# Hybrid layer: gated linear attention, biased softmax attention, convolutional feed-forward

A Trainium2 kernel in Tile, and a series of changes to it. Each change is traced through the code, then its result is given.

`stream` walks a list of weight jobs; `fetch` loads raw weights on the sync queue, up to five jobs past the current one, and `prepare` splits each into a high and a low part so that `mm3` can form near-fp32 products in PSUM banks. Further steps are attached to the jobs: chunked gated linear attention in `gla_a` and `gla_b`, softmax attention with a relative bias in `att_a` to `att_c`, gates, output projection and a convolutional feed-forward. The last projection uses seven block products instead of eight; their summed weights T1 to T4 are built in DRAM by `weight_sums` on the GpSimd queue, and three activation operands are spilled to DRAM and read back by `refill`. Tiles share slots by tag (69 for `u`, eight PSUM banks), and tracked reads and writes of SBUF, PSUM and DRAM tiles order the engines and queues. `issue_after` adds only an issue order on one engine.

## The inputs

The reference program's inputs, by name, type and shape:

~~~text
x: float32 [1, 512, 1024]
rel_bias: float32 [32, 8]
norm_mix: float32 [1, 1024]
w_in: float32 [1, 1024, 6672]
w_lr_up: float32 [1, 16, 512]
b_forget: float32 [1, 512]
gla_out_norm: float32 [1, 1024]
w_branch_gla: float32 [1, 1024, 1024]
w_branch_moba: float32 [1, 512, 1024]
w_out: float32 [1, 1024, 1024]
norm_ffn: float32 [1, 1024]
w_up: float32 [1, 1024, 5632]
conv_w: float32 [1, 3, 5632]
conv_b: float32 [1, 5632]
w_down: float32 [1, 2816, 1024]
norm_final: float32 [1024]
~~~

## The kernel

This version passes the check below.

~~~python
import math
from contextlib import ExitStack
import concourse.bass as bass
import concourse.masks as masks
import concourse.mybir as mybir
F32 = mybir.dt.float32
F32R = mybir.dt.float32r
BF16 = mybir.dt.bfloat16
I32 = mybir.dt.int32
ACT = mybir.ActivationFunctionType
OP = mybir.AluOpType
P = 128
T = 512
NT = T // P
D = 1024
KD = D // P
GH, DK, DV, RANK = 4, 128, 256, 16
TAU = 16.0
MH, DH = 8, 64
FF = 2816
NF = FF // P
EPS = 1e-6
NEG = -1e30
BUCKETS, MAXDIST = 32, 128
C_QA, C_KA, C_VA, C_RA, C_LR = 0, 512, 1024, 2048, 3072
C_QB, C_KB, C_VB, C_G = 3088, 3600, 4112, 4624
V_GMIX, V_BF, V_GON, V_GFFN, V_CB, V_CW = 0, 8, 12, 20, 28, 72
V_N = V_CW + 3 * 2 * NF
N_U, N_WR, N_WS = 69, 5, 4
AHEAD, FETCH, N_IDLE, LAST, GLA_STEP = 3, 5, 36, 5, 2
NPR = NF // 2
HT = T // 2
WB = NPR * T
CHUNK = WB // 4
def hybrid_layer(tc, xT, x_nat, vecs, rel_bias, onehot, w_qa, w_t, w_lr, w_va, w_vb, w_lr_up,
                 w_gla, w_moba, w_out, w_up, w_down, g_fin, out):
    nc = tc.nc
    with ExitStack() as ctx:
        pool = lambda *a, **k: ctx.enter_context(tc.tile_pool(*a, **k))
        cst = pool(name="cst", bufs=1)
        wp = pool(name="wp", bufs=1)
        up = pool(name="up", bufs=1)
        sp = pool(name="sp", bufs=1)
        ps = pool(name="ps", bufs=1, space=bass.MemoryType.PSUM)
        dr = pool(name="dr", bufs=1, space=bass.MemoryType.DRAM)
        def U(name, dt=F32):
            return up.tile([P, T], dt, name=name, tag="u", bufs=N_U)
        def bank(name):
            return ps.tile([P, T], F32, name=name, tag="bank", bufs=8)
        def small(name, n=4):
            return sp.tile([P, n], F32, name=name, tag=f"small{n}", bufs=16)
        def split(hi, lo, src):
            return (nc.scalar.activation(hi, src, ACT.Copy).ins,
                    nc.vector.tensor_tensor(lo, src, hi.bitcast(F32), OP.subtract).ins)
        def pair(name, src):
            h, l = U(f"{name}_h", F32R), U(f"{name}_l", F32R)
            split(h, l, src)
            return h, l
        def mm3(o, a, b, start, stop):
            (ah, al), (bh, bl) = a, b
            nc.tensor.matmul(o, ah, bh, start=start, stop=False)
            nc.tensor.matmul(o, ah, bl, start=False, stop=False)
            nc.tensor.matmul(o, al, bh, start=False, stop=stop)
        def cut(t, sl):
            return t[0][:, sl], t[1][:, sl]
        jobs, loads = [], []
        do = lambda f, *a: (lambda: f(*a))
        def job(name, src, run, after=None):
            jobs.append([name, src, run, after or []])
        def fetch(j):
            name, src = jobs[j][:2]
            raw = wp.tile([P, 1024], F32, name=f"{name}_r", tag="wr", bufs=N_WR)
            if src.shape[1:] == (T,):
                raw = raw[:, 0:T]
            loads.append(nc.sync.dma_start(raw, src).ins)
            jobs[j][1] = raw
        def prepare(j):
            name, raw = jobs[j][:2]
            hi = wp.tile([P, 1024], F32R, name=f"{name}_h", tag="wh", bufs=N_WS)
            lo = wp.tile([P, 1024], F32R, name=f"{name}_l", tag="wl", bufs=N_WS)
            if raw.shape[1] == T:
                hi, lo = hi[:, 0:T], lo[:, 0:T]
            with tc.issue_after(start[0]), tc.issue_after(start[1]):
                split(hi, lo, raw)
            jobs[j][1] = (hi, lo)
        fetched, ready = 0, 0
        def ahead(n):
            nonlocal fetched, ready
            while fetched < min(n + FETCH, len(jobs)):
                fetch(fetched)
                fetched += 1
            while ready < min(n + AHEAD, len(jobs)):
                prepare(ready)
                ready += 1
        def stream():
            for n in range(len(jobs)):
                ahead(n + 1)
                jobs[n][2](jobs[n][1])
                for step in jobs[n][3]:
                    step()
        const = nc.const_aps.tensor(1.0, (P, P), BF16)
        idle = bank("idle")
        for _ in range(N_IDLE):
            nc.tensor.matmul(idle[:, 0:P], const, const, start=True, stop=True)
        warm = small("warm")
        nc.scalar.activation(warm, const[:, 0:NT], ACT.Exp)
        vec = cst.tile([P, V_N], F32, name="vec")
        xraw, wq, hT = [], [], []
        nc.scalar.dma_start(vec[:, 0:V_CB], vecs[:, 0:V_CB])
        for k in range(KD):
            xr, wr = U(f"xr{k}"), U(f"wqr{k}")
            nc.sync.dma_start(xr, xT[k])
            for c in ([bass.ts(0, T // 2), bass.ts(1, T // 2)] if k == 0 else [slice(0, T)]):
                nc.sync.dma_start(wr[:, c], w_qa[k][:, c])
            xraw.append(xr)
            wq.append(wr)
        nc.sync.dma_start(vec[:, V_CB:], vecs[:, V_CB:])
        rb = cst.tile([BUCKETS, MH], F32, name="rb")
        nc.sync.dma_start(rb, rel_bias)
        oh = U("oh")
        nc.sync.dma_start(oh[:BUCKETS, : 2 * P], onehot)
        lr_raw = cst.tile([P, KD, RANK], F32, name="lr_raw")
        nc.sync.dma_start(lr_raw, w_lr)
        wlu = U("wlu")
        nc.sync.dma_start(wlu, w_lr_up)
        xn = {}
        for i in range(NT):
            for half in range(2):
                xn[i, half] = U(f"xn{i}{half}")
                nc.sync.dma_start(xn[i, half], x_nat[bass.ts(i, P), bass.ts(half, T)])
        wqs = []
        for k in range(KD):
            g = vec[:, V_GMIX + k : V_GMIX + k + 1]
            h, l = U(f"hh{k}", F32R), U(f"hl{k}", F32R)
            wh, wl = U(f"wqh{k}", F32R), U(f"wql{k}", F32R)
            nc.scalar.activation(h, xraw[k], ACT.Copy, scale=g)
            if k == 0:
                with tc.manual_schedule(engines={mybir.EngineType.DVE}):
                    for n in range(2):
                        c = bass.ts(n, T // 2)
                        nc.vector.tensor_copy(wh[:, c], wq[k][:, c])
                        if n == 0:
                            nc.vector.scalar_tensor_tensor(l, xraw[k], g, h.bitcast(F32), OP.mult, OP.subtract)
                        nc.vector.tensor_tensor(wl[:, c], wq[k][:, c], wh[:, c].bitcast(F32), OP.subtract)
            else:
                nc.vector.scalar_tensor_tensor(l, xraw[k], g, h.bitcast(F32), OP.mult, OP.subtract)
                start = split(wh, wl, wq[k])
            hT.append((h, l))
            wqs.append((wh, wl))
        ident = cst.tile([P, P], F32, name="ident")
        masks.make_identity(nc, ident)
        ones = cst.tile([P, 1], F32, name="ones")
        nc.gpsimd.memset(ones, 1.0)
        mhalf = cst.tile([P, NT], F32, name="mhalf")
        nc.gpsimd.memset(mhalf, -0.5)
        chain = cst.tile([P, T], F32, name="chain")
        nc.gpsimd.memset(chain, 1.0)
        nc.gpsimd.memset(chain[:, 0:T:P], 0.0)
        causal = cst.tile([P, GH, P], F32, name="causal")
        nc.gpsimd.memset(causal, 1.0)
        nc.gpsimd.affine_select(causal, causal, pattern=[[0, GH], [1, P]], compare_op=OP.is_ge, fill=0.0, base=0,
                                channel_multiplier=-1)
        power = {}
        def rsqrt(name, ss, n, n_cols):
            r = small(name, n_cols)
            nc.vector.tensor_scalar(r, ss, 1.0 / n, EPS, OP.mult, OP.add)
            power[name] = nc.gpsimd.tensor_tensor(r, r, mhalf[:, :n_cols], OP.pow).ins
            return r
        def rms_col(name, sq):
            st = bank(f"{name}_st")
            for i in range(NT):
                nc.tensor.matmul(st[:, i : i + 1], sq[:, bass.ts(i, P)], ones, start=True, stop=True)
            return rsqrt(f"{name}_c", st[:, 0:NT], D, NT)
        def rms_row(name, col, row):
            b = bank(f"{name}_b")
            for i in range(NT):
                nc.tensor.matmul(b[:, bass.ts(i, P)], col[:, i : i + 1].broadcast_to([P, P]), ident,
                                 start=True, stop=True)
            nc.vector.tensor_copy(row, b)
        ss1 = small("ss1", 2 * NT)
        for i in range(NT):
            for half in range(2):
                j_ = U(f"jx{i}{half}")
                nc.scalar.activation(j_, xn[i, half], ACT.Square, accum_out=ss1[:, 2 * i + half : 2 * i + half + 1])
        qa_ps = [bank(f"qa{m}") for m in range(GH)]
        for k in range(KD):
            for m in range(GH):
                mm3(qa_ps[m], cut(wqs[k], bass.ts(m, P)), hT[k], k == 0, k == KD - 1)
        lr = cst.tile([P, KD, 2 * RANK], F32R, name="lr")
        with tc.issue_after(start[0]), tc.issue_after(start[1]):
            nc.scalar.activation(lr[:, :, 0:RANK], lr_raw, ACT.Copy)
            nc.vector.tensor_tensor(lr[:, :, RANK:], lr_raw, lr[:, :, 0:RANK].bitcast(F32), OP.subtract)
        lr_ps = bank("lr_ps")
        for k in range(KD):
            nc.tensor.matmul(lr_ps[: 2 * RANK, :], lr[:, k, :], hT[k][0], start=k == 0, stop=False)
            nc.tensor.matmul(lr_ps[: 2 * RANK, :], lr[:, k, :], hT[k][1], start=False, stop=k == KD - 1)
        rrow = cst.tile([P, T], F32, name="rrow")
        ssum = small("ssum")
        ss2v = ss1.rearrange("p (i h) -> p i h", h=2)
        nc.vector.tensor_tensor(ssum, ss2v[:, :, 0], ss2v[:, :, 1], OP.add)
        rcol = rsqrt("n1_c", ssum, D, NT)
        alr, wls = U("alr", F32R), U("wls", F32R)
        qa = {}
        def norm_row():
            rms_row("n1", rcol, rrow)
            R2 = 2 * RANK
            d = U("alr_d")
            nc.vector.tensor_tensor(d[:R2, :], lr_ps[:R2, :], rrow[:R2, :], OP.mult)
            nc.scalar.activation(alr[:R2, :], d[:R2, :], ACT.Copy)
            nc.vector.tensor_tensor(alr[R2 : 2 * R2, :], d[:R2, :], alr[:R2, :].bitcast(F32), OP.subtract)
            nc.scalar.activation(alr[2 * R2 :, :], alr[: 2 * R2, :].bitcast(F32), ACT.Copy)
            nc.scalar.activation(wls, wlu, ACT.Copy)
            nc.vector.tensor_tensor(wls[2 * R2 :, :], wlu[2 * R2 :, :], wls[2 * R2 :, :].bitcast(F32), OP.subtract)
            for m in range(GH):
                qa[m] = U(f"qaT{m}")
                nc.vector.scalar_tensor_tensor(qa[m], qa_ps[m], DK ** -0.5, rrow, OP.mult, OP.mult)
        FW = 3 * P
        fd = dr.tile([MH, P, FW], F32, name="fd")
        def bias_spread():
            bias_ps = bank("bias_ps")
            nc.tensor.matmul(bias_ps[:MH, : 2 * P], rb, oh[:BUCKETS, : 2 * P], start=True, stop=True)
            fb = cst.tile([MH, FW], F32, name="fb")
            nc.gpsimd.memset(fb, NEG)
            nc.vector.tensor_copy(fb[:, 0 : 2 * P], bias_ps[:MH, 0 : 2 * P])
            nc.gpsimd.dma_start(fd[:, 0, :], fb)
            for h in range(MH):
                nc.gpsimd.dma_start(fd[h, 1:, :], fd[h, 0:1, :].broadcast_to([P - 1, FW]))
        def t_job(name, src, tiles, nk, evac, after=None, before=None):
            def run(w):
                o = bank(name)
                for k in range(nk):
                    mm3(o, cut(w, bass.ts(k, P)), tiles[k], k == 0, k == nk - 1)
                for step in before or []:
                    step()
                evac(o)
            job(name, src, run, after)
        def n_jobs(name, w_src, evac, afters=None):
            n = KD // 2
            os_ = []
            for j in range(n):
                def run(w, j=j):
                    if j == 0:
                        os_.extend(bank(f"{name}{i}") for i in range(NT))
                    for s in range(2):
                        k = 2 * j + s
                        for i in range(NT):
                            mm3(os_[i], cut(hT[k], bass.ts(i, P)), cut(w, bass.ts(s, T)), k == 0, k == KD - 1)
                    if j == n - 1:
                        for i in range(NT):
                            evac(i, os_[i])
                job(f"{name}{j}", w_src[j], run, (afters or {}).get(j))
        qt, kt, qd, ke, dec, ex = {}, {}, {}, {}, {}, {}
        v3 = lambda t: t.rearrange("p (c i) -> p c i", c=NT)
        def decay(h):
            z = bank(f"z{h}")
            nc.tensor.matmul(z, wls[:, bass.ts(h, P)], alr, start=True, stop=True)
            bf = vec[:, V_BF + h : V_BF + h + 1]
            e, m, b = U(f"e{h}"), U(f"m{h}"), U(f"b{h}")
            nc.scalar.activation(e, z, ACT.Abs, bias=bf)
            nc.vector.tensor_scalar(m, z, bf, 0.0, OP.add, OP.min)
            nc.scalar.activation(e, e, ACT.Exp, scale=-1.0)
            nc.scalar.activation(e, e, ACT.Ln, bias=1.0)
            nc.vector.tensor_tensor(m, m, e, OP.subtract)
            nc.vector.tensor_tensor_scan(b, chain, m, 0.0, OP.mult, OP.add)
            b3 = v3(b)
            d1, d2 = U(f"d1{h}"), U(f"d2{h}")
            nc.vector.tensor_tensor(v3(d1), b3, b3[:, :, P // 2 - 1 : P // 2].broadcast_to([P, NT, P]), OP.subtract)
            nc.vector.tensor_tensor(v3(d2), b3[:, :, P - 1 : P].broadcast_to([P, NT, P]), b3, OP.subtract)
            eb, eq = U(f"eb{h}"), U(f"eq{h}")
            nc.scalar.activation(eb, b, ACT.Exp, scale=1.0 / TAU)
            nc.scalar.activation(eq, d1, ACT.Exp, scale=1.0 / TAU)
            nc.scalar.activation(d1, d1, ACT.Exp, scale=-1.0 / TAU)
            nc.scalar.activation(d2, d2, ACT.Exp, scale=1.0 / TAU)
            dc = small(f"dec{h}")
            nc.vector.tensor_copy(dc, eb[:, P - 1 : T : P])
            dec[h] = dc
            nc.vector.tensor_tensor(eq, eq, qa[h], OP.mult)
            nc.vector.tensor_tensor(eb, eb, qa[h], OP.mult)
            qt[h] = eq
            qd[h] = pair(f"qd{h}", eb)
            ex[h] = d1, d2
        kas = {}
        def ka_evac(h):
            def f(o):
                if h == 0:
                    norm_row()
                kas[h] = U(f"kaT{h}")
                nc.vector.tensor_tensor(kas[h], o, rrow, OP.mult)
            return f
        def keys(h):
            d1, d2 = ex[h]
            nc.vector.tensor_tensor(d1, d1, kas[h], OP.mult)
            nc.vector.tensor_tensor(d2, d2, kas[h], OP.mult)
            kt[h], ke[h] = d1, d2
        va = {}
        def va_evac(half):
            def f(i, o):
                h, l = U(f"vah{half}{i}", F32R), U(f"val{half}{i}", F32R)
                r = rcol[:, i : i + 1]
                nc.scalar.activation(h, o, ACT.Copy, scale=r)
                nc.vector.scalar_tensor_tensor(l, o, r, h.bitcast(F32), OP.mult, OP.subtract)
                va[half, i] = (h, l)
            return f
        B11, B12, B21, B22 = (w_down[b] for b in range(4))
        T1, T2, T3, T4 = (dr.tile([P, WB], F32, name=f"wsum{b}") for b in range(1, 5))
        sums_ = [(o, a, op, bass.ts(c, CHUNK))
                 for o, first_, second in ((T1, B11, B12), (T2, T1, B22), (T3, B12, B22), (T4, T2, B21))
                 for a, op in ((first_, None), (second, OP.add)) for c in range(WB // CHUNK)]
        def weight_sums(n, ins):
            for _ in range(min(n, len(sums_))):
                o, a, op, c = sums_.pop(0)
                with tc.issue_after(ins):
                    nc.gpsimd.dma_start(o[:, c], a[:, c], **({"accum_op": op} if op else {}))
        S = {}
        o_n, at, kes = {}, {}, {}
        def gla_a(c):
            tc_ = bass.ts(c, P)
            a_ps = bank(f"a_ps{c}")
            for h in range(GH):
                nc.tensor.matmul(a_ps[:, bass.ts(h, P)], kt[h][:, tc_], qt[h][:, tc_], start=True, stop=True)
            a = U(f"a{c}")
            nc.gpsimd.memset(a, 0.0)
            nc.vector.copy_predicated(a, causal.rearrange("p h i -> p (h i)").bitcast(I32), a_ps)
            at[c] = pair(f"at{c}", a)
            if c < NT - 1:
                ke_ps = bank(f"ke_ps{c}")
                for h in range(GH):
                    nc.tensor.transpose(ke_ps[:, bass.ts(h, P)], ke[h][:, tc_], ident)
                kes[c] = pair(f"ke{c}", ke_ps)
        def gla_b(c):
            tc_ = bass.ts(c, P)
            val = lambda h: cut(va[h // 2, c], bass.ts(h % 2, DV))
            if c < NT - 1:
                s_ps = [bank(f"s_ps{c}{i}") for i in range(2)]
                for h in range(GH):
                    mm3(s_ps[h // 2][:, bass.ts(h % 2, DV)], cut(kes[c], bass.ts(h, P)), val(h), True, True)
                for i in range(2):
                    s = U(f"s{c}{i}")
                    if c == 0:
                        nc.vector.tensor_copy(s, s_ps[i])
                    else:
                        for hh in range(2):
                            w_ = bass.ts(hh, DV)
                            nc.vector.scalar_tensor_tensor(s[:, w_], S[c, i][0][:, w_], dec[2 * i + hh][:, c : c + 1],
                                                           s_ps[i][:, w_], OP.mult, OP.add)
                    S[c + 1, i] = (s, pair(f"s{c}{i}", s))
            o_ps = [bank(f"o_ps{c}{i}") for i in range(2)]
            for h in range(GH):
                o = o_ps[h // 2][:, bass.ts(h % 2, DV)]
                mm3(o, cut(at[c], bass.ts(h, P)), val(h), True, c == 0)
                if c > 0:
                    mm3(o, cut(qd[h], tc_), cut(S[c, h // 2][1], bass.ts(h % 2, DV)), False, True)
            ss = small(f"ss{c}")
            for h in range(GH):
                junk = sp.tile([P, DV], F32, name=f"junk{c}{h}", tag="junk", bufs=2)
                nc.scalar.activation(junk, o_ps[h // 2][:, bass.ts(h % 2, DV)], ACT.Square, accum_out=ss[:, h : h + 1])
            r = rsqrt(f"ro{c}", ss, DV, GH)
            weight_sums(3 if c else 0, power[f"ro{c}"])
            for i in range(2):
                n_ = U(f"on{c}{i}")
                for hh in range(2):
                    nc.scalar.activation(n_[:, bass.ts(hh, DV)], o_ps[i][:, bass.ts(hh, DV)], ACT.Copy,
                                         scale=r[:, 2 * i + hh : 2 * i + hh + 1])
                o_n[c, i] = n_
        qs, ks, vb = {}, {}, {}
        def qb_evac(p):
            def f(o):
                d = U(f"qb{p}")
                nc.vector.scalar_tensor_tensor(d, o, DH ** -0.5, rrow, OP.mult, OP.mult)
                for n in range(2):
                    q = U(f"qs{p}{n}", F32R)
                    hi, lo = bass.ts(n, DH), bass.ts(1 - n, DH)
                    nc.scalar.activation(q[hi, :], d[hi, :], ACT.Copy)
                    nc.vector.tensor_tensor(q[lo, :], d[hi, :], q[hi, :].bitcast(F32), OP.subtract)
                    qs[2 * p + n] = q
            return f
        def kb_evac(p):
            def f(o):
                d = U(f"kb{p}")
                nc.vector.tensor_tensor(d, o, rrow, OP.mult)
                for n in range(2):
                    h, l = U(f"kbh{p}{n}", F32R), U(f"kbl{p}{n}", F32R)
                    own, other = bass.ts(n, DH), bass.ts(1 - n, DH)
                    nc.scalar.activation(h[own, :], d[own, :], ACT.Copy)
                    nc.scalar.activation(h[other, :], d[own, :], ACT.Copy)
                    nc.vector.tensor_tensor(l[own, :], d[own, :], h[own, :].bitcast(F32), OP.subtract)
                    nc.scalar.activation(l[other, :], l[own, :].bitcast(F32), ACT.Copy)
                    ks[2 * p + n] = (h, l)
            return f
        def vb_evac(i, o):
            r = rcol[:, i : i + 1]
            for g in range(2):
                t = U(f"vb{g}{i}", F32R)
                t4 = t.rearrange("p (h s d) -> p h s d", h=4, s=2)
                o3 = o[:, bass.ts(g, 4 * DH)].rearrange("p (h d) -> p h d", h=4)
                nc.scalar.activation(t4[:, :, 0, :], o3, ACT.Copy, scale=r)
                nc.vector.scalar_tensor_tensor(t4[:, :, 1, :], o3, r, t4[:, :, 0, :].bitcast(F32), OP.mult, OP.subtract)
                vb[g, i] = t
        lg, pt, ob, biases = {}, {}, {}, {}
        def bias_load(h):
            bias = U(f"bias{h}")
            nc.gpsimd.dma_start(bias[:, 2 * P :], bass.AP(tensor=fd.tensor, offset=fd.offset + h * P * FW + P - 1,
                                                          ap=[[FW - 1, P], [1, 2 * P]]))
            nc.gpsimd.tensor_copy(bias[:, : 2 * P], bias[:, 2 * P : 2 * P + 1].broadcast_to([P, 2 * P]))
            biases[h] = bias
        def att_a(h):
            mx, sm = small(f"mx{h}"), small(f"sm{h}")
            b3, b20, b1 = bank(f"l3_{h}"), bank(f"l20_{h}"), bank(f"l1_{h}")
            rows_ = {}
            l_ps = {3: b3, 2: b20[:, P:], 0: b20[:, :P], 1: b1}
            for i in l_ps:
                w_ = P * (i + 1)
                q = qs[h][:, bass.ts(i, P)]
                nc.tensor.matmul(l_ps[i][:, :w_], q, ks[h][0][:, :w_], start=True, stop=False)
                nc.tensor.matmul(l_ps[i][:, :w_], q, ks[h][1][:, :w_], start=False, stop=True)
            for i in l_ps:
                w_ = P * (i + 1)
                rows_[i] = U(f"lg{h}{i}")
                nc.vector.tensor_tensor_reduce(rows_[i][:, :w_], l_ps[i][:, :w_], biases[h][:, T - w_:], 1.0, -3e38,
                                               OP.add, OP.max, mx[:, i : i + 1])
            nc.vector.tensor_scalar(mx, mx, -1.0, None, OP.mult)
            for i in range(NT):
                w_ = P * (i + 1)
                nc.scalar.activation(rows_[i][:, :w_], rows_[i][:, :w_], ACT.Exp, bias=mx[:, i : i + 1],
                                     accum_out=sm[:, i : i + 1])
            nc.vector.reciprocal(sm, sm)
            for i in range(NT):
                w_ = P * (i + 1)
                nc.vector.tensor_scalar(rows_[i][:, :w_], rows_[i][:, :w_], sm[:, i : i + 1], None, OP.mult)
            lg[h] = rows_
        def att_b(h):
            pt[h] = []
            for j in range(NT):
                w_ = T - P * j
                p_ps = bank(f"p_ps{h}{j}")
                for i in range(j, NT):
                    nc.tensor.transpose(p_ps[:, bass.ts(i - j, P)], lg[h][i][:, bass.ts(j, P)], ident)
                ph, pl = U(f"ph{h}{j}", F32R), U(f"pl{h}{j}", F32R)
                split(ph[:, :w_], pl[:, :w_], p_ps[:, :w_])
                pt[h].append((ph[:, :w_], pl[:, :w_]))
        def att_c(h):
            if h % 2 == 0:
                ob[h // 2] = U(f"obh{h // 2}", F32R), U(f"obl{h // 2}", F32R)
            o = bank(f"ob_ps{h}")
            for j in range(NT):
                v = vb[h // 4, j][:, bass.ts(h % 4, P)]
                for s in range(2):
                    nc.tensor.matmul(o[:, P * j :], v, pt[h][j][s], start=j == 0 and s == 0, stop=j == NT - 1 and s == 1)
            lo = U(f"obx{h}")
            sl = bass.ts(h % 2, DH)
            oh_, ol_ = ob[h // 2]
            nc.scalar.activation(lo[sl, :], o[DH:, :], ACT.Copy)
            nc.vector.tensor_tensor(lo[sl, :], o[:DH, :], lo[sl, :], OP.add)
            split(oh_[sl, :], ol_[sl, :], lo[sl, :])
        ras, gts, oa = {}, {}, {}
        def row_evac(d, m, name):
            def f(o):
                d[m] = U(f"{name}{m}")
                nc.vector.tensor_tensor(d[m], o, rrow, OP.mult)
            return f
        def oa_fin(m):
            s = U(f"sg{m}")
            nc.scalar.activation(s, ras[m], ACT.Sigmoid)
            nc.vector.scalar_tensor_tensor(s, ras[m], vec[:, V_GON + m : V_GON + m + 1], s, OP.mult, OP.mult)
            t_ps = bank(f"oaT{m}")
            w_ = bass.ts(m % 4, P)
            for c in range(NT):
                nc.tensor.transpose(t_ps[:, bass.ts(c, P)], o_n[c, m // 4][:, w_], ident)
            nc.vector.tensor_tensor(s, t_ps, s, OP.mult)
            oa[m] = pair(f"oa{m}", s)
        mix, h2T, x2T, x2 = {}, {}, {}, {}
        NM = MH * DH // P
        def bb_job(mm, after=None):
            def run(w):
                for s in range(2):
                    m = 2 * mm + s
                    o = bank(f"bb{m}")
                    for k in range(NM):
                        mm3(o, cut(w, bass.ts(s * NM + k, P)), ob[k], k == 0, k == NM - 1)
                    g = gts[KD + m]
                    nc.scalar.activation(g, g, ACT.Sigmoid)
                    nc.vector.tensor_tensor(g, o, g, OP.mult)
            job(f"bb{mm}", w_moba[mm], run, after)
        def ba_evac(m):
            def f(o):
                g = gts[m]
                nc.scalar.activation(g, g, ACT.Sigmoid)
                nc.vector.tensor_tensor(g, o, g, OP.mult)
                nc.vector.tensor_tensor(g, g, gts[KD + m], OP.add)
                mix[m] = pair(f"mix{m}", g)
            return f
        sq2 = {}
        def x_load(m):
            x2T[m] = U(f"x2T{m}")
            nc.sync.dma_start(x2T[m], xT[m])
        def out_evac(m):
            def f(o):
                t = x2T[m]
                nc.vector.tensor_tensor(t, o, t, OP.add)
                g = vec[:, V_GFFN + m : V_GFFN + m + 1]
                h, l = U(f"h2h{m}", F32R), U(f"h2l{m}", F32R)
                nc.scalar.activation(h, t, ACT.Copy, scale=g)
                nc.vector.scalar_tensor_tensor(l, t, g, h.bitcast(F32), OP.mult, OP.subtract)
                h2T[m] = (h, l)
                s = U(f"sq2{m}")
                nc.scalar.activation(s, t, ACT.Square)
                if m == 0:
                    sq2[0] = s
                else:
                    nc.gpsimd.tensor_tensor(sq2[0], sq2[0], s, OP.add)
            return f
        row2 = cst.tile([P, T], F32, name="row2")
        def x2_back(i, half):
            t_ps = bank(f"x2_ps{i}{half}")
            for q in range(4):
                nc.tensor.transpose(t_ps[:, bass.ts(q, P)], x2T[4 * half + q][:, bass.ts(i, P)], ident)
            x2[i, half] = U(f"x2{i}{half}")
            nc.scalar.activation(x2[i, half], t_ps, ACT.Copy)
        ys, gT, first = {}, {}, {}
        def up_evac(f, half):
            def run(o):
                if f == 0 and half == 0:
                    first["col"] = rms_col("n2", sq2[0])
                    first["o"] = o
                    return
                if f == 0:
                    rms_row("n2", first["col"], row2)
                    up_tile(f, 0, first["o"])
                up_tile(f, half, o)
            return run
        def up_tile(f, half, o):
            e = half * NF + f
            y, u = U(f"y{half}_{f}"), U(f"u{half}_{f}")
            w_ = lambda j: vec[:, V_CW + 3 * e + j : V_CW + 3 * e + j + 1]
            nc.vector.tensor_tensor(u, o, row2, OP.mult)
            nc.scalar.activation(y, u, ACT.Identity, scale=w_(2), bias=vec[:, V_CB + e : V_CB + e + 1])
            nc.vector.scalar_tensor_tensor(y[:, 1:], u[:, : T - 1], w_(1), y[:, 1:], OP.mult, OP.add)
            nc.vector.scalar_tensor_tensor(y[:, 2:], u[:, : T - 2], w_(0), y[:, 2:], OP.mult, OP.add)
            ys[half] = y
            if half:
                a, b = ys[0], ys[1]
                nc.scalar.activation(a, a, ACT.Silu)
                nc.vector.tensor_tensor(a, a, b, OP.mult)
                ffn_pair(f, a)
        opA, spill = {}, {n: dr.tile([P, NPR * HT], F32, name=f"spill{n}") for n in ("S6", "S7", "S4")}
        held = {}
        lo_, hi_ = slice(0, HT), slice(HT, T)
        def operand(name, p, src):
            t = U(f"{name}_{p}", F32R)
            split(t[:, lo_], t[:, hi_], src)
            opA[name, p] = (t[:, lo_], t[:, hi_])
        def ffn_pair(f, a):
            p = f // 2
            if f % 2 == 0:
                held["e"] = a
                operand("A11", p, a[:, lo_])
                return
            e = held["e"]
            operand("A12", p, a[:, lo_])
            operand("A22", p, a[:, hi_])
            s56, s74 = U(f"s56_{p}"), U(f"s74_{p}")
            nc.vector.tensor_tensor(s56[:, lo_], a[:, hi_], e[:, hi_], OP.subtract)
            operand("S5", p, s56[:, lo_])
            nc.vector.tensor_tensor(s56[:, hi_], e[:, lo_], s56[:, lo_], OP.subtract)
            nc.vector.scalar_tensor_tensor(s74[:, lo_], e[:, lo_], -1.0, e[:, hi_], OP.mult, OP.subtract)
            nc.vector.tensor_tensor(s74[:, hi_], a[:, lo_], s56[:, hi_], OP.subtract)
            c = bass.ts(p, HT)
            nc.gpsimd.dma_start(spill["S6"][:, c], s56[:, hi_])
            nc.gpsimd.dma_start(spill["S7"][:, c], s74[:, lo_])
            i_ = nc.gpsimd.dma_start(spill["S4"][:, c], s74[:, hi_]).ins
            weight_sums(3, i_)
        refills = {}
        def refill(name, q):
            n = min(T, NPR * HT - q * T)
            r = U(f"{name}r{q}")
            nc.sync.dma_start(r[:, :n], spill[name][:, q * T : q * T + n])
            refills[name, q] = r[:, :n]
        def resplit(name, q):
            r = refills.pop((name, q))
            n = r.shape[1]
            h, l = U(f"{name}h{q}", F32R), U(f"{name}l{q}", F32R)
            split(h[:, :n], l[:, :n], r)
            for k in range(n // HT):
                opA[name, 2 * q + k] = h[:, bass.ts(k, HT)], l[:, bass.ts(k, HT)]
        gf, keep = [], {}
        acc = {}
        NH = NT // 2
        def d_mm(name, o, wd, p, i, start, stop, cols=slice(0, T)):
            mm3(o, cut(opA[name, p], bass.ts(i, P)), (wd[0][:, cols], wd[1][:, cols]), start, stop)
        def add_to(i, half, t, op=OP.add):
            nc.vector.tensor_tensor(x2[i, half], x2[i, half], t, op)
        def done(prod):
            for i in range(NH):
                o = acc[prod][i]
                if prod == "P1" or prod == "P5":
                    keep[prod, i] = U(f"keep_{prod}{i}")
                    nc.scalar.activation(keep[prod, i], o, ACT.Copy)
                    add_to(i, int(prod == "P5"), o)
                elif prod == "P2":
                    add_to(i, 0, o)
                elif prod == "P6":
                    u, v = keep["P1", i], keep["P5", i]
                    nc.vector.tensor_tensor(u, o, u, OP.subtract)
                    add_to(i, 1, u)
                    add_to(i + NH, 0, u)
                    nc.vector.tensor_tensor(v, v, u, OP.add)
                    add_to(i + NH, 1, v, OP.subtract)
                elif prod == "P3":
                    final(i, 1, [o])
                elif prod == "P7":
                    nc.vector.tensor_tensor(x2[i + NH, 1], x2[i + NH, 1], o, OP.subtract)
                    add_to(i + NH, 0, o)
        def down_job(prod, name, src, q):
            np_ = min(2, NPR - 2 * q)
            def run(w):
                ws = [cut(w, bass.ts(k, T)) for k in range(np_)]
                if q == 0:
                    acc[prod] = [bank(f"{prod}_{i}") for i in range(NH)]
                    if prod == "P1":
                        for half in range(2):
                            t = U(f"gf{half}")
                            nc.sync.dma_start(t, g_fin[bass.ts(half, T)].partition_broadcast(P))
                            gf.append(t)
                last = prod == "P4"
                for k in range(np_):
                    p = 2 * q + k
                    if last and p >= NPR - LAST:
                        late.append((p, ws[k]))
                        continue
                    for i in range(NH):
                        d_mm(name, acc[prod][i], ws[k], p, i, p == 0,
                             p == NPR - 1 or last and i == NH - 1 and p == NPR - LAST - 1)
                if p == NPR - 1:
                    if last:
                        ending(name)
                    else:
                        done(prod)
            job(f"{prod}{q}", src[:, q * 2 * T : q * 2 * T + np_ * T], run,
                [do(f, n, q) for f, n in around.get(prod, [])])
        late, outs = [], []
        around = {"P1": [(refill, "S6")], "P5": [(resplit, "S6"), (refill, "S4")], "P2": [(resplit, "S4")],
                  "P6": [(refill, "S7")], "P3": [(resplit, "S7")]}
        def ending(name):
            for p, w in late:
                d_mm(name, acc["P4"][0], w, p, 0, False, p == NPR - 1)
            with tc.issue_after(loads[-1]):
                for o_, t in outs:
                    nc.sync.dma_start(o_, t)
            outs.clear()
            add_to(NT - 1, 0, acc["P4"][1])
            tails = [bank(f"tail{q}")[:, 0:HT] for q in range(2)]
            for q in range(2):
                for p, w in late:
                    d_mm(name, tails[q], w, p, 1, p == NPR - LAST, p == NPR - 1, bass.ts(q, HT))
            final(NT - 2, 0, [acc["P4"][0]])
            final(NT - 1, 0, tails)
            for o_, t in outs:
                nc.sync.dma_start(o_, t)
        def final(i, half, parts):
            s3 = small(f"s3{i}")
            m, r3 = small(f"m3{i}", 1), small(f"r3{i}", 1)
            xg = [U(f"xg{i}{h}") for h in range(2)]
            last = i == NT - 1
            def square(h, sl, n):
                j_ = U(f"jf{i}{n}")
                nc.scalar.activation(j_[:, sl], x2[i, h][:, sl], ACT.Square, accum_out=s3[:, n : n + 1])
            def gain(h, sl):
                nc.vector.tensor_tensor(xg[h][:, sl], x2[i, h][:, sl], gf[h][:, sl], OP.mult)
            def mean(n):
                if n == 0:
                    nc.vector.tensor_scalar(m, s3[:, 0:1], 1.0 / D, EPS, OP.mult, OP.add)
                else:
                    nc.vector.scalar_tensor_tensor(m, s3[:, n : n + 1], 1.0 / D, m, OP.mult, OP.add)
            square(1 - half, slice(0, T), 0)
            mean(0)
            gain(1 - half, slice(0, T))
            w_ = T // len(parts)
            with tc.manual_schedule(engines={mybir.EngineType.DVE}):
                for n, o in enumerate(parts):
                    c = bass.ts(n, w_)
                    nc.vector.tensor_tensor(x2[i, half][:, c], o, x2[i, half][:, c], OP.add)
                    square(half, c, n + 1)
                    if n:
                        mean(n)
                    gain(half, c)
                mean(len(parts))
            nc.gpsimd.tensor_tensor(r3, m, mhalf[:, 0:1], OP.pow)
            for h in (1 - half, half):
                o = xg[h]
                if h == half:
                    nc.scalar.activation(o, o, ACT.Copy, scale=r3)
                else:
                    (nc.vector if last else nc.gpsimd).tensor_scalar(o, o, r3, None, OP.mult)
                outs.append((out[bass.ts(i, P), bass.ts(h, T)], o))
        for h in range(GH):
            t_job(f"ka{h}", w_t[h], hT, KD, ka_evac(h), [do(decay, h - 1), do(keys, h - 1)] if h else None)
        for half in range(2):
            n_jobs(f"va{half}", w_va[half], va_evac(half),
                   {0: [do(decay, GH - 1), do(keys, GH - 1)], 2: [bias_spread]} if half == 0 else None)
        gla = [[] for _ in range(12)]
        for c in range(NT):
            gla[GLA_STEP * c].append(do(gla_a, c))
            gla[GLA_STEP * c + 2].append(do(gla_b, c))
        gla[9].append(do(bias_load, 0))
        gla[10].append(do(bias_load, 1))
        for p in range(MH // 2):
            t_job(f"qb{p}", w_t[4 + p], hT, KD, qb_evac(p), None, gla[2 * p])
            t_job(f"kb{p}", w_t[8 + p], hT, KD, kb_evac(p), None, gla[2 * p + 1])
        n_jobs("vb", w_vb, vb_evac, {j: gla[8 + j] for j in range(NT)})
        slots = [[] for _ in range(3 * KD + 4)]
        for h in range(MH):
            a = (h * 5) // 2
            slots[a].append(do(att_a, h))
            slots[a + 2].append(do(att_b, h))
            slots[a + 3].append(do(att_c, h))
            if h + 2 < MH:
                slots[a].append(do(bias_load, h + 2))
        for m in range(KD):
            slots[20 + m // 2].append(do(oa_fin, m))
        for m in range(KD):
            t_job(f"ra{m}", w_t[12 + m], hT, KD, row_evac(ras, m, "ra"), slots[m])
        for m in range(2 * KD):
            t_job(f"g{m}", w_t[20 + m], hT, KD, row_evac(gts, m, "gt"), slots[KD + m])
        for mm in range(KD // 2):
            bb_job(mm, [])
        for m in range(KD):
            t_job(f"ba{m}", w_gla[m], oa, KD, ba_evac(m), [do(x_load, m)])
        for m in range(KD):
            t_job(f"xo{m}", w_out[m], mix, KD, out_evac(m))
        for f in range(NF):
            t_job(f"ua{f}", w_up[f], h2T, KD, up_evac(f, 0), [do(x2_back, f // 2, f % 2)] if f < 2 * NT else None)
            t_job(f"ub{f}", w_up[NF + f], h2T, KD, up_evac(f, 1))
        for prod, name, src in (("P1", "A11", B11), ("P5", "S5", T1), ("P2", "A12", B21), ("P6", "S6", T2),
                                ("P3", "S4", B22), ("P7", "S7", T3), ("P4", "A22", T4)):
            for q in range((NPR + 1) // 2):
                down_job(prod, name, src, q)
        stream()
def _onehot():
    import numpy as np
    d = np.arange(2 * P - 1, -1, -1)
    exact = BUCKETS // 2
    large = exact + (np.log(np.maximum(d, 1).astype(np.float32) / exact) / math.log(MAXDIST / exact)
                     * (BUCKETS - exact)).astype(np.int32)
    bucket = np.where(d < exact, d, np.minimum(large, BUCKETS - 1))
    return (np.arange(BUCKETS)[:, None] == bucket[None, :]).astype(np.float32)
def _layout(i):
    import numpy as np
    i = {k: np.asarray(v) for k, v in i.items()}
    w_in = i["w_in"][0]
    def cols(w):
        k, m = w.shape
        return w.reshape(k // P, P, m // P, P).transpose(2, 1, 0, 3).reshape(m // P, P, k)
    def rows(w):
        k, m = w.shape
        return w.reshape(k // (2 * P), 2, P, m).transpose(0, 2, 1, 3).reshape(k // (2 * P), P, 2 * m)
    def vec(v):
        return v.reshape(-1, P).T
    onehot = _onehot()
    x = i["x"][0]
    seg = lambda a, n: w_in[:, a : a + n]
    w_t = np.concatenate([cols(seg(C_KA, 512)), cols(seg(C_QB, 512)), cols(seg(C_KB, 512)), cols(seg(C_RA, 1024)),
                          cols(seg(C_G, 2048))], axis=0)
    cw = i["conv_w"][0].reshape(3, 2 * NF, P).transpose(2, 1, 0).reshape(P, 2 * NF * 3)
    vecs = np.concatenate([vec(i["norm_mix"][0]), vec(i["b_forget"][0]), vec(i["gla_out_norm"][0]),
                           vec(i["norm_ffn"][0]), vec(i["conv_b"][0]), cw], axis=1)
    arrays = dict(
        xT=x.T.reshape(KD, P, T),
        x_nat=x,
        vecs=vecs,
        rel_bias=i["rel_bias"],
        onehot=onehot,
        w_qa=seg(C_QA, 512).reshape(KD, P, 512),
        w_t=w_t,
        w_lr=seg(C_LR, RANK).reshape(KD, P, RANK).transpose(1, 0, 2),
        w_va=np.stack([rows(seg(C_VA, 512)), rows(seg(C_VA + 512, 512))]),
        w_vb=rows(seg(C_VB, 512)),
        w_lr_up=np.concatenate([i["w_lr_up"][0]] * 8, axis=0),
        w_gla=cols(i["w_branch_gla"][0]),
        w_moba=cols(i["w_branch_moba"][0]).reshape(KD // 2, 2, P, MH * DH).transpose(0, 2, 1, 3),
        w_out=cols(i["w_out"][0]),
        w_up=cols(i["w_up"][0]),
        w_down=i["w_down"][0].reshape(NPR, 2, P, 2, T).transpose(1, 3, 2, 0, 4).reshape(4, P, WB),
        g_fin=i["norm_final"],
    )
    return {k: np.ascontiguousarray(v) for k, v in arrays.items()}
def kernel(**inputs):
    import numpy as np
    import concourse.bacc as bacc
    import concourse.tile as tile
    from concourse.bass_utils import run_bass_kernel_spmd
    nc = bacc.Bacc("TRN2", target_bir_lowering=False, num_devices=1)
    arrays = _layout(inputs)
    aps = [nc.dram_tensor(k, v.shape, mybir.dt.from_np(v.dtype), kind="ExternalInput").ap() for k, v in arrays.items()]
    out = nc.dram_tensor("out", (T, D), F32, kind="ExternalOutput").ap()
    with tile.TileContext(nc) as tc:
        hybrid_layer(tc, *aps, out)
    r = run_bass_kernel_spmd(nc, [arrays], core_ids=[0])
    return r.results[0]["out"].reshape(1, T, D)
~~~

## The check

Each version is built for the chip and then run in the instruction-level simulator with its race detector on. The run must end, and the outputs must be finite and agree with the reference within bounds. A version can fail by a data race (a PSUM bank conflict among them), a semaphore race, a deadlock, NaN or inf, wrong values, a read of memory that it has not written, or a refusal by the build. The simulator fills memory that was never written with NaN and refuses most reads of bytes that still belong to an earlier tile. Tile gives a tile its slot at its first write; tiles of one tag take their slots in the order in which the code first writes them, while other ready work may be reordered; a deadlock over slots is found when the kernel is built.

## Change 1, to the kernel above

~~~diff
--- before.py
+++ after.py
@@ -303,14 +303,19 @@
             return f
         B11, B12, B21, B22 = (w_down[b] for b in range(4))
         T1, T2, T3, T4 = (dr.tile([P, WB], F32, name=f"wsum{b}") for b in range(1, 5))
-        sums_ = [(o, a, op, bass.ts(c, CHUNK))
-                 for o, first_, second in ((T1, B11, B12), (T2, T1, B22), (T3, B12, B22), (T4, T2, B21))
-                 for a, op in ((first_, None), (second, OP.add)) for c in range(WB // CHUNK)]
+        chunks = [bass.ts(c, CHUNK) for c in range(WB // CHUNK)]
+        copies = [(o, a, c) for o, a in ((T1, B11), (T2, B22), (T3, B12), (T4, B21)) for c in chunks]
+        sums_ = [(o, a, c) for o, a in ((T1, B12), (T2, T1), (T3, B22), (T4, T2)) for c in chunks]
+        def weight_copies(n):
+            for _ in range(n):
+                o, a, c = copies.pop(0)
+                with tc.issue_after(loads[-1]):
+                    nc.sync.dma_start(o[:, c], a[:, c])
         def weight_sums(n, ins):
             for _ in range(min(n, len(sums_))):
-                o, a, op, c = sums_.pop(0)
+                o, a, c = sums_.pop(0)
                 with tc.issue_after(ins):
-                    nc.gpsimd.dma_start(o[:, c], a[:, c], **({"accum_op": op} if op else {}))
+                    nc.gpsimd.dma_start(o[:, c], a[:, c], accum_op=OP.add)
         S = {}
         o_n, at, kes = {}, {}, {}
         def gla_a(c):
@@ -355,7 +360,7 @@
                 junk = sp.tile([P, DV], F32, name=f"junk{c}{h}", tag="junk", bufs=2)
                 nc.scalar.activation(junk, o_ps[h // 2][:, bass.ts(h % 2, DV)], ACT.Square, accum_out=ss[:, h : h + 1])
             r = rsqrt(f"ro{c}", ss, DV, GH)
-            weight_sums(3 if c else 0, power[f"ro{c}"])
+            weight_sums(2 if c > 1 else 0, power[f"ro{c}"])
             for i in range(2):
                 n_ = U(f"on{c}{i}")
                 for hh in range(2):
@@ -401,7 +406,8 @@
             bias = U(f"bias{h}")
             nc.gpsimd.dma_start(bias[:, 2 * P :], bass.AP(tensor=fd.tensor, offset=fd.offset + h * P * FW + P - 1,
                                                           ap=[[FW - 1, P], [1, 2 * P]]))
-            nc.gpsimd.tensor_copy(bias[:, : 2 * P], bias[:, 2 * P : 2 * P + 1].broadcast_to([P, 2 * P]))
+            i_ = nc.gpsimd.tensor_copy(bias[:, : 2 * P], bias[:, 2 * P : 2 * P + 1].broadcast_to([P, 2 * P])).ins
+            weight_sums(2 if h > 1 else 0, i_)
             biases[h] = bias
         def att_a(h):
             mx, sm = small(f"mx{h}"), small(f"sm{h}")
@@ -565,10 +571,8 @@
             nc.vector.scalar_tensor_tensor(s74[:, lo_], e[:, lo_], -1.0, e[:, hi_], OP.mult, OP.subtract)
             nc.vector.tensor_tensor(s74[:, hi_], a[:, lo_], s56[:, hi_], OP.subtract)
             c = bass.ts(p, HT)
-            nc.gpsimd.dma_start(spill["S6"][:, c], s56[:, hi_])
-            nc.gpsimd.dma_start(spill["S7"][:, c], s74[:, lo_])
-            i_ = nc.gpsimd.dma_start(spill["S4"][:, c], s74[:, hi_]).ins
-            weight_sums(3, i_)
+            for n, t in (("S6", s56[:, hi_]), ("S7", s74[:, lo_]), ("S4", s74[:, hi_])):
+                nc.sync.dma_start(spill[n][:, c], t)
         refills = {}
         def refill(name, q):
             n = min(T, NPR * HT - q * T)
@@ -695,8 +699,11 @@
         for h in range(GH):
             t_job(f"ka{h}", w_t[h], hT, KD, ka_evac(h), [do(decay, h - 1), do(keys, h - 1)] if h else None)
         for half in range(2):
-            n_jobs(f"va{half}", w_va[half], va_evac(half),
-                   {0: [do(decay, GH - 1), do(keys, GH - 1)], 2: [bias_spread]} if half == 0 else None)
+            steps = [[do(weight_copies, 1)] for _ in range(KD // 2)]
+            if half == 0:
+                steps[0] += [do(decay, GH - 1), do(keys, GH - 1)]
+                steps[2].append(bias_spread)
+            n_jobs(f"va{half}", w_va[half], va_evac(half), dict(enumerate(steps)))
         gla = [[] for _ in range(12)]
         for c in range(NT):
             gla[GLA_STEP * c].append(do(gla_a, c))
@@ -704,8 +711,8 @@
         gla[9].append(do(bias_load, 0))
         gla[10].append(do(bias_load, 1))
         for p in range(MH // 2):
-            t_job(f"qb{p}", w_t[4 + p], hT, KD, qb_evac(p), None, gla[2 * p])
-            t_job(f"kb{p}", w_t[8 + p], hT, KD, kb_evac(p), None, gla[2 * p + 1])
+            t_job(f"qb{p}", w_t[4 + p], hT, KD, qb_evac(p), [do(weight_copies, 1)], gla[2 * p])
+            t_job(f"kb{p}", w_t[8 + p], hT, KD, kb_evac(p), [do(weight_copies, 1)], gla[2 * p + 1])
         n_jobs("vb", w_vb, vb_evac, {j: gla[8 + j] for j in range(NT)})
         slots = [[] for _ in range(3 * KD + 4)]
         for h in range(MH):
~~~

The change splits each weight sum into a plain copy on the sync queue and an accumulating DMA on GpSimd, respaces both, and moves the spill stores to the sync queue. Two things are to be checked: whether the `weight_copies` and `weight_sums` calls drain `copies` and `sums_` exactly, with each chunk copied before it is accumulated, and whether the sync queue's spills cannot block loads they depend on.

`WB // CHUNK` is 5632 // 1408 = 4, so `copies` and `sums_` hold 16 entries each. `weight_copies` pops one after each of eight `va` jobs, four `qb` jobs and four `kb` jobs: 16. `weight_sums` takes 2 in `gla_b` for c = 2 and 3, and 2 in `bias_load` for h = 2 to 7: 4 + 12 = 16. The first call sits in `gla[6]`, inside the run of `qb3`, with 14 copies traced, and takes T1 chunks 0 and 1, copied first. The next follows `vb0`, after all 16. Copy and accumulation touch one DRAM tile, so the tracked dependency makes GpSimd wait for the copy to complete. Both lists drain, in order.

A spill is traced in job n = 69 + 2f, after `ahead(n + 1)` has traced loads through job n + 5. Its operand comes from the matmuls of jobs up to n, whose loads precede it. While it waits it can hold back the sync-queue DMAs behind it, such as loads of jobs from n + 6 on, and none of these feeds that pair's `s56` or `s74`. No circle can close.

Verdict: it passes the check.

Result: the version passed the check.

## Change 2, on top of change 1

~~~diff
--- before.py
+++ after.py
@@ -406,8 +406,7 @@
             bias = U(f"bias{h}")
             nc.gpsimd.dma_start(bias[:, 2 * P :], bass.AP(tensor=fd.tensor, offset=fd.offset + h * P * FW + P - 1,
                                                           ap=[[FW - 1, P], [1, 2 * P]]))
-            i_ = nc.gpsimd.tensor_copy(bias[:, : 2 * P], bias[:, 2 * P : 2 * P + 1].broadcast_to([P, 2 * P])).ins
-            weight_sums(2 if h > 1 else 0, i_)
+            nc.gpsimd.tensor_copy(bias[:, : 2 * P], bias[:, 2 * P : 2 * P + 1].broadcast_to([P, 2 * P]))
             biases[h] = bias
         def att_a(h):
             mx, sm = small(f"mx{h}"), small(f"sm{h}")
@@ -513,7 +512,8 @@
                 if m == 0:
                     sq2[0] = s
                 else:
-                    nc.gpsimd.tensor_tensor(sq2[0], sq2[0], s, OP.add)
+                    i_ = nc.gpsimd.tensor_tensor(sq2[0], sq2[0], s, OP.add).ins
+                    weight_sums(2 if m == KD - 1 else 0, i_)
             return f
         row2 = cst.tile([P, T], F32, name="row2")
         def x2_back(i, half):
~~~

The change removes the `weight_sums` call from `bias_load` and adds one for two chunks after the last `sq2[0]` addition in `out_evac`. Two things are to be checked: whether the remaining `weight_sums` calls together issue all sixteen entries of `sums_` before T1 to T4 are fetched, and whether `i_` is a GpSimd instruction behind which `issue_after` can queue the DMAs.

`sums_` starts with 16 entries, four chunks for each of T1 to T4. The printed takers are `gla_b`, 2 at c = 2 and 2 at c = 3, and `out_evac`, 2 at m = 7. That is 6. They pop T1 chunks 0 to 3 and T2 chunks 0 and 1. Ten entries stay in the list.

`i_` is the instruction of `nc.gpsimd.tensor_tensor`, and the DMAs behind it are `nc.gpsimd.dma_start`, so the issue edge lies on one engine and holds.

The fault is the count. The 16 `weight_copies` have filled every chunk, so the data are finite but incomplete: T2 columns 2816 to 5631 hold B22 without T1, T3 holds B12 without B22, and T4 holds B21 without T2. `fetch` loads these for P6, P7 and P4. From pair 5 on, P6 multiplies by wrong weights, and P7 and P4 do so for all 11 pairs. `done`, `ending` and `final` fold these products into `x2`, which is normalised and stored, so the output has wrong values.

Verdict: it gives wrong values.

Result: the version gave wrong values.

~~~text
output 0 (1, 512, 1024): relative error 4.649e-01 (under 2e-2 is asked for); farthest at (0, 418, 359): -0.19345039129257202 for 2.5293021202087402
~~~

## Change 3, on top of change 1

~~~diff
--- before.py
+++ after.py
@@ -513,7 +513,8 @@
                 if m == 0:
                     sq2[0] = s
                 else:
-                    nc.gpsimd.tensor_tensor(sq2[0], sq2[0], s, OP.add)
+                    i_ = nc.gpsimd.tensor_tensor(sq2[0], sq2[0], s, OP.add).ins
+                    weight_sums(2 if m == KD - 1 else 0, i_)
             return f
         row2 = cst.tile([P, T], F32, name="row2")
         def x2_back(i, half):
@@ -571,8 +572,10 @@
             nc.vector.scalar_tensor_tensor(s74[:, lo_], e[:, lo_], -1.0, e[:, hi_], OP.mult, OP.subtract)
             nc.vector.tensor_tensor(s74[:, hi_], a[:, lo_], s56[:, hi_], OP.subtract)
             c = bass.ts(p, HT)
-            for n, t in (("S6", s56[:, hi_]), ("S7", s74[:, lo_]), ("S4", s74[:, hi_])):
-                nc.sync.dma_start(spill[n][:, c], t)
+            nc.gpsimd.dma_start(spill["S6"][:, c], s56[:, hi_])
+            nc.gpsimd.dma_start(spill["S7"][:, c], s74[:, lo_])
+            i_ = nc.gpsimd.dma_start(spill["S4"][:, c], s74[:, hi_]).ins
+            weight_sums(3, i_)
         refills = {}
         def refill(name, q):
             n = min(T, NPR * HT - q * T)
~~~

The change adds a two-chunk `weight_sums` call after the last `sq2[0]` addition, returns the three spill stores to the GpSimd queue, and calls `weight_sums` after them. Two things are to be checked: whether the added calls are harmless whatever number of entries `sums_` still holds, and whether each `spill` store issued from GpSimd is ordered before the sync-queue `refill` that reads it.

`sums_` begins with 16 entries. `gla_b` takes 2 + 2 and `bias_load` takes 2 for each of h = 2 to 7, the last in `slots[12]`, which belongs to job `g4`: 4 + 12 = 16. The call in `out_evac` at m = 7 comes with job `xo7` and those in `ffn_pair` come later still. Each evaluates `range(min(n, len(sums_)))` with length 0, so neither a pop nor a DMA follows. The added calls are harmless.

The stores write `spill[...][:, c]` with `c = bass.ts(p, HT)` for p = 0 to 10, that is 11 × 256 = 2816 columns, the whole tile. The last are traced in `ub21`; the first `refill` follows job `P10`, the first of product P1, and reads 512 columns, the sixth reading 256. Queue order does not help here: the Trainium skill ("DMA: Bandwidth & Descriptors") gives only the completion semaphore as an order between DMAs. The `spill` tiles are tracked, so the read after write makes the sync queue wait for the stores' completion. `refill` reads complete data.

Verdict: it passes the check.

Result: the version passed the check.

## Change 4, on top of change 3

~~~diff
--- before.py
+++ after.py
@@ -360,7 +360,7 @@
                 junk = sp.tile([P, DV], F32, name=f"junk{c}{h}", tag="junk", bufs=2)
                 nc.scalar.activation(junk, o_ps[h // 2][:, bass.ts(h % 2, DV)], ACT.Square, accum_out=ss[:, h : h + 1])
             r = rsqrt(f"ro{c}", ss, DV, GH)
-            weight_sums(2 if c > 1 else 0, power[f"ro{c}"])
+            weight_sums(3 if c else 0, power[f"ro{c}"])
             for i in range(2):
                 n_ = U(f"on{c}{i}")
                 for hh in range(2):
~~~

The change makes `gla_b` request three weight sums for every chunk index after zero, where it requested two for indices above one. Two things are to be checked: whether each accumulation now issued earlier follows the `weight_copies` entry that fills its destination chunk and the sum that completes its source, and whether later `weight_sums` calls tolerate `sums_` running out sooner.

`gla_b(1)` sits in `gla[4]`, inside the run of `qb2`. By then eight `va` copies and those of `qb0`, `kb0`, `qb1` and `kb1` are traced: 12, which fill T1, T2 and T3. It pops T1 chunks 0 to 2. `gla_b(2)`, inside `qb3` with 14 copies traced, pops T1 chunk 3 and T2 chunks 0 and 1. `gla_b(3)`, after `vb0` with all 16, pops T2 chunks 2 and 3 and T3 chunk 0. Every destination was copied earlier, and T2 starts after T1's four sums. The Trainium skill ("DMA: Bandwidth & Descriptors") asks an accumulating DMA to wait for the earlier DMA's semaphore on the same bytes; the tracked DRAM tiles supply that wait, and likewise for T1 as source.

Nine entries are gone, so seven remain. `bias_load` takes 2, 2, 2 and 1 for h = 2 to 5, ending with T4 chunk 3. The calls for h = 6 and 7, in `out_evac` and in `ffn_pair` meet `min(n, len(sums_))` equal to 0 and issue nothing. All 16 sums go out once.

Verdict: it passes the check.

Result: the version passed the check.

## Change 5, to the kernel above

~~~diff
--- before.py
+++ after.py
@@ -507,7 +507,8 @@
                 if m == 0:
                     sq2[0] = s
                 else:
-                    nc.gpsimd.tensor_tensor(sq2[0], sq2[0], s, OP.add)
+                    i_ = nc.gpsimd.tensor_tensor(sq2[0], sq2[0], s, OP.add).ins
+                    weight_sums(2 if m == KD - 1 else 0, i_)
             return f
         row2 = cst.tile([P, T], F32, name="row2")
         def x2_back(i, half):
~~~

The change adds a `weight_sums` call for two entries after the last GpSimd addition into `sq2[0]`, ahead of the calls in `ffn_pair`. Two things are to be checked: whether the entries of `sums_` still go out in an order that copies each chunk before accumulating into it, and whether all of them are issued before `fetch` reads T1 to T4.

`sums_` lists 32 entries: for each of T1 to T4 four plain copies, then four accumulations. `pop(0)` keeps that order, so a chunk's copy always stands four entries before its accumulation. T2's copies are entries 9 to 12, behind T1's accumulations 5 to 8; T4's are 25 to 28, behind T2's 13 to 16. `gla_b` takes 9, and the new call takes entries 10 and 11, T2 chunks 1 and 2, whose T1 sums are entries 6 and 7. Each entry's read or write of a tracked DRAM tile makes it wait for the earlier DMA on those bytes. The order is kept.

After 9 + 2, 21 entries remain, which seven `ffn_pair` calls of 3 exhaust at p = 6, f = 13, in `ub13`, job 69 + 26 = 95. P1 is jobs 112 to 117, so T1 is first needed by job 118. `ahead(n + 1)` fetches jobs below n + 6, so job 118 is fetched in iteration 113, and T2 to T4 later. Every sum is traced before its reader, which then waits for it.

Verdict: it passes the check.

Result: the version passed the check.

## Change 6, to the kernel above

~~~diff
--- before.py
+++ after.py
@@ -401,7 +401,8 @@
             bias = U(f"bias{h}")
             nc.gpsimd.dma_start(bias[:, 2 * P :], bass.AP(tensor=fd.tensor, offset=fd.offset + h * P * FW + P - 1,
                                                           ap=[[FW - 1, P], [1, 2 * P]]))
-            nc.gpsimd.tensor_copy(bias[:, : 2 * P], bias[:, 2 * P : 2 * P + 1].broadcast_to([P, 2 * P]))
+            i_ = nc.gpsimd.tensor_copy(bias[:, : 2 * P], bias[:, 2 * P : 2 * P + 1].broadcast_to([P, 2 * P])).ins
+            weight_sums(2 if h > 1 else 0, i_)
             biases[h] = bias
         def att_a(h):
             mx, sm = small(f"mx{h}"), small(f"sm{h}")
~~~

The change adds a `weight_sums` call for two entries to `bias_load` for heads above one, queued behind its GpSimd `tensor_copy`. Two things are to be checked: whether the copies and accumulations popped from `sums_` keep their dependencies through T1 to T4 when issued earlier, and whether the added DMAs on the GpSimd queue leave later `bias_load` transfers able to complete before `att_a` reads `biases`.

The list has 32 entries, four copies then four accumulations for each of T1 to T4, popped from the front. `gla_b` takes entries 1 to 9. `bias_load` for h = 2 to 7 takes 10 to 21, and `ffn_pair` the last 11 as 3, 3, 3 and 2, done at f = 7, job 83. Entries 10 and 11 copy T1 chunks 1 and 2 into T2; the sums they need, entries 6 and 7, went out in `gla_b(2)` and `gla_b(3)`. Tracked accesses to the DRAM tiles make each DMA wait for the one it builds on, and `fetch` first reads T1 in iteration 113. The dependencies hold.

The added DMAs take their sources only from T1, B12 and B22, and write T2 and T3 in DRAM; they take no `u` slot and, beyond the issue order behind `tensor_copy`, wait for their data only on earlier sums. None needs an attention result, so the GpSimd queue passes them and reaches the next `bias_load`. `bias_load(h + 2)` is in slot (5h)//2 and `att_a(h + 2)` five slots later; its `tensor_tensor_reduce` reads `biases[h]` behind a tracked dependency. Every bias arrives first.

Verdict: it passes the check.

Result: the version passed the check.
